# Two-layer transformer trunk: differential attention, pooling mixer, cross-attention, feed-forward

A Trainium2 kernel in Tile, and a series of changes to it. Each change is traced through the code, then its result is given.

The kernel keeps the token matrix in four SBUF tiles `X` and runs each layer's feed-forward, mixer and cross-attention phases over them, with a layer norm after each. Float32 products are made by `mm3`: ScalarE copies a high part, VectorE subtracts to get a low part, and TensorE adds three products in PSUM. Weights arrive by DMA in `raw` tiles and are split into `wh` and `wl` slots. `weave` interleaves two generators while the code is traced, so that one phase's matmuls fill the gaps of another. Dependencies and semaphores are derived from the tile accesses in code order, and `issue_after` and `queue_behind` add queue-order edges.

## The inputs

The reference program's inputs, by name, type and shape:

~~~text
x: float32 [1, 512, 1024]
mem: float32 [1, 256, 1024]
positions: int32 [1, 512]
ffn_w_in: float32 [2, 2, 1024, 5632]
ffn_w_out: float32 [2, 2, 2816, 1024]
ln_g: float32 [2, 4, 1024]
ln_b: float32 [2, 4, 1024]
da_w_qkv: float32 [1, 1024, 3072]
da_w_o: float32 [1, 1024, 1024]
da_lam_q: float32 [1, 2, 64]
da_lam_k: float32 [1, 2, 64]
da_subln_g: float32 [1, 128]
pool_w: float32 [1, 4, 256, 256]
pool_b: float32 [1, 4, 256]
pool_scale: float32 [1, 1024]
ret_w_qkvg: float32 [0, 1024, 6144]
ret_w_o: float32 [0, 2048, 1024]
xa_wq: float32 [2, 1024, 1024]
xa_wkv: float32 [2, 1024, 2048]
xa_wo: float32 [2, 1024, 1024]
~~~

## The kernel

This version passes the check below. Parts that the changes do not touch are left out, as marked.

~~~python
import math
from contextlib import ExitStack, contextmanager, nullcontext
import numpy as np
import concourse.bass as bass
import concourse.tile as tile
from concourse import mybir
F32 = mybir.dt.float32
F32R = mybir.dt.float32r
I32 = mybir.dt.int32
AF = mybir.ActivationFunctionType
ALU = mybir.AluOpType
AX = mybir.AxisListType
PSUM = bass.MemoryType.PSUM
P = 128
D = 1024
S = 512
NT = S // P
KC = D // P
DFF = 2816
FC = DFF // P
DEPTH = 2
MEM = 256
ALPHA = (2 * DEPTH) ** 0.25
EPS = 1e-5
DA_H = 8
DA_DK = 64
XA_H = 4
WINDOWS = (2, 4, 8, 16)
LAM_INIT = 0.8 - 0.6 * math.exp(-0.3 * 0)
NEG = -float(2.0**100)
BAND = P + 16
LEAD, GAP = 6000, 900
MAIN = (
# ... lines 34 to 38 left out
W = dict(
# ... lines 40 to 45 left out
STEPS = (
    ("mix", 0), ("mix", 1), ("mix", 2), ("turn", 0), ("mix", 3), ("turn", 1), ("last", 0),
    ("out", 0), ("turn", 2), ("out", 1), ("turn", 3), ("out", 2), ("out", 3),
)
SC_ORDER = (0, 1, 2, 3)
HALVES = (slice(0, DA_DK), slice(DA_DK, P))
FFN_TURNS = (((0, 1, 2), ()), ((3, 4), (0, 1)), ((5, 6), (2, 3)), ((7, 8), (4, 5)), ((9, 10), (6, 7)))
FFN_LAST = (8, 9, 10)
GATES = {"xa": (0, 1)}
LAST = ((0, 0), (0, 1), (1, 0), (1, 1), (0, 2), (1, 2), (0, 3), (1, 3))
TURNS = ((1, 2), (0, 3))
APART, ROUND, LINE = {"ffn": 64, "da": 448, "pool": 64}, 512, 480
INV_FREQ_BITS = (
    0x3F800000, 0x3F3FF911, 0x3F0FF59A, 0x3ED7E89B, 0x3EA1E89B, 0x3E72D423, 0x3E361887, 0x3E088D77,
    0x3DCCCCCD, 0x3D99940D, 0x3D6655C2, 0x3D2CBA15, 0x3D0186E3, 0x3CC2434F, 0x3C91AD39, 0x3C5A7BF2,
    0x3C23D70A, 0x3BF5B9B0, 0x3BB8449C, 0x3B8A2E77, 0x3B4F3E38, 0x3B1B690D, 0x3AE91528, 0x3AAEC98E,
# ... lines 62 to 90 left out
WAIT = object()
def drain(units):
    for _ in units:
        pass
def few(units, n):
    for _ in range(n):
        next(units, None)
class Trunk:
    def __init__(self, tc, a, out, upto=8):
        self.tc, self.nc, self.a, self.out, self.upto = tc, tc.nc, a, out, upto
        self.side, self.late, self.gates = [], [], []
        self.ln_next_gb, self.kv_bufs = None, 8
        self.apart = APART["ffn"]
    def warm(self, tile, bank, n):
        for _ in range(n):
            self.nc.tensor.matmul(bank, tile[:, :P], tile[:, P:], start=True, stop=True)
    def split(self, hi, lo, src):
        return (
            self.nc.scalar.copy(hi, src),
            self.nc.vector.tensor_sub(lo, src, hi.bitcast(F32)),
        )
    def split_scaled(self, hi, lo, src, scale):
        self.nc.scalar.activation(hi, src, AF.Copy, scale=scale)
        self.nc.vector.scalar_tensor_tensor(
            lo, src, scale, hi.bitcast(F32), ALU.mult, ALU.subtract
        )
    def act(self, tag, shape=(P, S), dtype=F32R):
        return self.phase[tag].tile(list(shape), dtype, tag=tag, name=tag, bufs=self.bufs[tag])
    def pair(self, tag, shape=(P, S)):
        return self.act(tag, shape), self.act(tag, shape)
    def pool(self, name, **k):
        return self.tc.tile_pool(name=name, bufs=1, reuse_waits="tile", **k)
    def pad(self, ctx, nbytes):
        if nbytes:
            pool = ctx.enter_context(self.pool("pad"))
            pool.tile([P, nbytes // 4], F32, tag="pad", name="pad")
    def to_x(self, ctx):
        self.pad(ctx, ROUND - self.apart)
    def to_w(self, ctx):
        self.pad(ctx, self.apart)
    @contextmanager
    def phase_pool(self, gain, spare, **bufs):
        self.gain, self.spare, self.bufs, self.phase = gain, spare, bufs, {}
        with ExitStack() as ctx:
            for t in bufs:
                if t == "_x":
                    self.to_x(ctx)
                elif t == "_w":
                    self.to_w(ctx)
                else:
                    self.phase[t] = self.stage.get(t) or ctx.enter_context(self.pool(t))
            yield
    @contextmanager
    def stage_pools(self, w, raw, order):
        with ExitStack() as ctx:
            self.stage = {}
            for n in order:
                if n == "wh" == order[0]:
                    self.to_w(ctx)
                if n == "mem":
                    self.to_x(ctx)
                self.stage[n] = ctx.enter_context(self.pool(n))
            self.banks = {n: ctx.enter_context(self.pool(n, space=PSUM)) for n in ("px", "py", "yz")}
            self.w_bufs, self.raw_bufs, self.aux_turn = w, raw, 0
            self.raw_rows = 2 if raw == dict(raw=4) else 4
            yield
    def raw_tile(self, shape, tag="raw"):
        return self.stage[tag].tile([P] + list(shape), F32, tag=tag, name=tag, bufs=self.raw_bufs[tag])
    def mm(self, name):
        return self.mmp.tile([P, S], F32, tag="mm", name=name)
    def aux(self, name, tag=None):
        if tag is None:
            tag = list(self.banks)[self.aux_turn % 3]
            self.aux_turn += 1
        return self.banks[tag].tile([P, S], F32, tag=tag, name=name, bufs=2)
    def small(self, tag, shape=(P, 2)):
        return self.smallp.tile(list(shape), F32, tag=tag, name=tag)
    def tmp(self, tag, shape=(P, S)):
        return self.act(tag, shape, F32)
    def mm3(self, out, w, x, start, stop, again=False):
        mm = self.nc.tensor.matmul
        self.first_mm = mm(out, w[0], x[0], start=start, stop=False, skip_group_check=again)
        mm(out, w[0], x[1], start=False, stop=False, skip_group_check=again)
        self.last_mm = mm(out, w[1], x[0], start=False, stop=stop, skip_group_check=again)
        return 3 * max(107, out.shape[-1] * 0.42)
    def weave(self, main, side, gap, lead=0):
        self.clock, credit, weight = 0, -lead, 1.0
        for ns in main:
            ns = ns or 0
            self.clock += ns
            credit += ns
            while credit >= gap * weight:
                credit -= gap * weight
                weight = next(side, WAIT)
                if weight is WAIT:
                    credit, weight = 0, 1.0
                weight = weight or 1.0
        self.clock = float("inf")
        drain(side)
    def raw(self, shape, src):
        t = self.raw_tile(shape)
        self.nc.sync.dma_start(t, src)
        return t
    def raw_cols(self, w, c0, width=256):
        raw = self.raw_tile((8, 256))
        self.last_load = self.nc.sync.dma_start(
            raw[:, :, :width], w[:, c0 : c0 + width].rearrange("(k p) n -> p k n", p=P)
        )
        return raw
    def split_weights(self, hi, lo, src):
        if not self.gates:
            return self.split(hi, lo, src)
        gate = self.gates.pop(0)
        act, dve = self.turned if gate == NT and not self.late else self.ends[min(gate, NT - 1)]
        with self.tc.issue_after(act.ins):
            self.nc.scalar.copy(hi, src)
        with self.tc.issue_after(dve.ins):
            self.nc.vector.tensor_sub(lo, src, hi.bitcast(F32))
    def hl(self, shape):
        return (
            self.stage["wh"].tile(shape, F32R, tag="wh", name="wh", bufs=self.w_bufs),
            self.stage["wl"].tile(shape, F32R, tag="wl", name="wl", bufs=self.w_bufs),
        )
    def cols(self, raw, j):
        w = self.hl([P, 8, P])
        self.split_weights(w[0], w[1], raw[:, :, j * P : (j + 1) * P])
        return w
    def cols_rope(self, c0, wait=False):
        nc = self.nc
        w = self.hl([P, 8, P])
# ... lines 221 to 223 left out
        nc.scalar.copy(hi, src)
        with self.tc.issue_after(self.turned[1].ins) if wait else nullcontext():
            for q in range(2):
                self.last_low = nc.vector.tensor_sub(
# ... lines 228 to 230 left out
    def wide(self, raw):
# ... lines 232 to 236 left out
        return got
    def rows(self, w, k0, kn, c0, homes=None):
        got = []
        for k in range(0, kn, self.raw_rows):
# ... lines 241 to 270 left out
    def load_gains(self, layer, i):
        got = [self.tmp(tag, (P, D)) for tag in self.gain]
        for t, n in zip(got, ("ln_g", "ln_b")):
            self.nc.sync.dma_start(t, self.a[n][layer, i][None].to_broadcast([P, D]))
        return got
    def begin_ln(self, layer, i, scale):
        self.ln_scale, self.ln_at = scale, (layer, i)
        self.ln_gb = self.load_gains(layer, i) if self.ln_next_gb is None else self.ln_next_gb
        self.ln_next_gb = None
        self.ends = []
        self.ln_next = ("pool" if layer else "da", "xa", "ffn", "ffn")[i]
        self.next_gates = GATES.get(self.ln_next, ())
        self.ln_sums = [
            self.smallp.tile([P, 2], F32, tag=f"sums{t}", name="sums", bufs=1) for t in range(NT)
        ]
        self.last_ln = layer * 4 + i + 1 == self.upto
        self.make_xt = not self.last_ln and self.ln_next != "pool"
        if self.make_xt:
            self.new_xt()
    def ln_add(self, t, half, scale, ps):
        X = self.X[t][:, half * S : (half + 1) * S]
# ... lines 292 to 294 left out
    def ln_token(self, t):
# ... lines 296 to 310 left out
        for i, c in enumerate(cols):
            begin = nc.vector.scalar_tensor_tensor(y[i], X[:, c], mean, g[i], ALU.add, ALU.mult)
        for i, c in enumerate(cols):
            end = nc.vector.scalar_tensor_tensor(X[:, c], y[i], rstd, b[i], ALU.mult, ALU.add)
            if self.last_ln:
                nc.sync.dma_start(self.out[t * P : (t + 1) * P, c], X[:, c])
        self.ends.append((square, end))
        self.begins = square, begin
        if t == NT - 1:
            self.gates = list(self.next_gates)
        if self.make_xt:
            self.late.append(t)
    def last_summed(self, c0, ps):
        nc, X, n = self.nc, self.X[NT - 1], ps.shape[-1]
        x = X[:, c0 : c0 + n]
        if c0 == 0:
# ... lines 327 to 362 left out
        for y, c in zip(self.end_y, halves):
            nc.vector.scalar_tensor_tensor(X[:, c], y, e["var"], b[:, c], ALU.mult, ALU.add)
            nc.sync.dma_start(self.out[(NT - 1) * P :, c], X[:, c])
    def summed(self, half, t, scale, ps):
        self.ln_add(t, half, scale, ps)
        if self.late and (half, t) in TURNS:
            self.turn_late(len(self.late) - 1)
        if half:
            self.ln_token(t)
    def turn_late(self, wait=0):
        while self.late[wait:]:
            t = self.late.pop(0)
            for half in range(2):
                self.turn(t, half)
    def new_xt(self):
        self.xh = [self.xtp.tile([P, 4, S], F32R, tag="xh", name="xh") for _ in range(2)]
        self.xl = [self.xtp.tile([P, 4, S], F32R, tag="xl", name="xl") for _ in range(2)]
        self.factors = self.factor_views()
    def turn(self, t, half, tag="px"):
        bank = tag if "ra" in self.stage else self.turn_banks and self.turn_banks[half]
        pt = self.aux("pt", bank).rearrange("p (c n) -> p c n", c=4)
# ... lines 384 to 394 left out
    def queue_behind(self, ins, first):
        info = mybir.DependencyInfo(mybir.DependencyClass.NoSync, mybir.DependencyReason.DATA)
        self.tc.add_manual_dep(ins.ins, first.ins.name, info, reason="queue_behind")
    def behind(self):
        return self.tc.issue_after(self.last_mm.ins)
    @contextmanager
    def after(self, group):
        with ExitStack() as ctx:
            for i in group:
                ctx.enter_context(self.tc.issue_after(i.ins))
            yield
    def transpose4(self, pt, blocks):
        self.turns = [self.nc.tensor.transpose(pt[:, j], b, self.ident) for j, b in enumerate(blocks)]
        self.last_turn = self.turns[-1]
    def to_tokens(self, parts, w, k0, kn, first, last, scale, homes=(None, None), ready=None):
        nc = self.nc
        ws, order = [None, None], LAST if last else sorted(LAST)
        self.sum_begins, self.sum_ends = [], []
        early = order[:3] if ready else ()
        def weights(half):
            if ws[half] is None:
                ws[half] = self.rows(w, k0, kn, half * S, homes[half])
        def some(ps, half, t, ks):
            o = slice(t * P, (t + 1) * P)
            for k in ks:
                h = parts[k]
                ns = self.mm3(
                    ps, (h[0][:, o], h[1][:, o]), ws[half][k], k == 0, k == kn - 1, bool(early)
                )
                if k == 0:
                    self.sum_begins.append(self.first_mm)
                yield ns
        if early:
            out_turns = self.turns
            sums = [self.mm("ps"), self.mm("ps"), self.aux("ps", "px")]
            for n, (half, t) in enumerate(early):
                weights(half)
                yield from some(sums[n], half, t, range(ready - (n == 2)))
            for turn in out_turns:
                self.queue_behind(turn, self.last_mm)
            yield from some(sums[2], *early[2], (ready - 1,))
        for n, (half, t) in enumerate(order):
            c = slice(half * S, (half + 1) * S)
            weights(half)
            if n < len(early):
                ps = sums[n]
                yield from some(ps, half, t, range(ready, kn))
            else:
                ps = self.mm("ps")
                yield from some(ps, half, t, range(kn))
            self.sum_ends.append(self.last_mm)
            if last:
                self.summed(half, t, scale if first else 1.0, ps)
            else:
                X = self.X[t][:, c]
                nc.vector.scalar_tensor_tensor(
                    X, X, scale if first else 1.0, ps, ALU.mult, ALU.add
                )
                yield None
    def ffn(self, layer, j, ln, beside=()):
        w_in, w_out = self.a["ffn_w_in"][layer, j], self.a["ffn_w_out"][layer, j]
        self.seven_of, self.factors = {}, self.factor_tiles()
        nc, n, beside = self.nc, len(FFN_TURNS), iter(beside)
        at_start = bool(self.load_rest)
        downs = {i: self.down(d, w_out, 2.0 * ALPHA if i == 1 else 1.0) for i, (_, d) in enumerate(FFN_TURNS) if d}
        def start(turn):
            ups = FFN_TURNS[turn][0]
            early = (2, 1, 1) if turn == 0 else (0, 0)
            rest = self.load_rest.pop if turn == 0 and at_start else lambda: lambda: None
            got = [self.up(w_in, u, lane, early[lane], rest() if lane == 0 else None) for lane, u in enumerate(ups)]
            for lane, g in enumerate(got):
                next(g)
# ... lines 467 to 498 left out
        if at_start:
            next(works[0])
            for w in (works[1], second, second, works[1], works[2], works[2], works[0]):
                with self.behind():
                    next(w)
        else:
            for w in (second, *works[1:], second, downs[1]):
                next(w)
        for turn in range(n):
            behind = turn == n - 1
            for step in range(1 if turn == 0 else 0, 9 if behind else 7):
                if turn == 0 and (step == 3 or step == 2 and at_start):
                    next(second)
                if step == 4:
                    if behind:
                        coming = [self.plain_down(w_out, layer, j, ln, beside)]
                    else:
                        coming = start(turn + 1)
                        if at_start and turn == 0:
                            with self.tc.issue_after(self.last_load.ins):
# ... lines 519 to 540 left out
    def factor_tiles(self):
        new = lambda: [self.act("xe", (P, 4, 2 * P)) for _ in range(3)]
        return self.factor_views() + list(zip(new(), new()))
    def second_factors(self):
        nc, F, H = self.nc, self.factors, 2 * P
        s1, a21, a11, a12 = (self.tmp("hb", (P, 4, H)) for i in range(4))
        s2 = self.tmp("sr", (P, 4, H))
        def sums():
            for r, (hi, lo) in zip((a11, a12), F):
                nc.vector.tensor_tensor(r, hi.bitcast(F32), lo.bitcast(F32), ALU.add)
# ... lines 551 to 585 left out
    def up(self, w, u, lane, early, between):
# ... lines 587 to 594 left out
        def more(t, *block):
            nc.gpsimd.dma_start(t, source(*block), accum_op=ALU.add)
        def operand(raw, *behind):
            v = self.hl([P, 4, H])
            with self.after([act for act, _ in behind]):
                hi = nc.scalar.copy(v[0], raw)
            with self.after([dve for _, dve in behind]):
                lo = nc.vector.tensor_sub(v[1], raw, v[0].bitcast(F32))
            splits.append((hi, lo))
            return v
        def product(ps, v, a, start=False, passes=False):
            if passes or between and start and a == 0:
                by_passes(ps, v, a)
                return
            x = self.factors[a]
            for j in range(2):
                o = slice(j * P, (j + 1) * P)
                for k in range(4):
                    self.mm3(
                        ps[:, j], (v[0][:, k, o], v[1][:, k, o]), (x[0][:, k], x[1][:, k]),
                        start and j == k == 0, j == 1 and k == 3, True,
                    )
# ... lines 617 to 653 left out
        else:
            product(x, v, 0, True, third and at_start)
        p1 = sp()
        nc.scalar.copy(p1, x)
        yield
        y = bank(self.aux("y", yz))
        with self.tc.high_priority() if not v2 and not at_start else nullcontext():
            v2 = v2 or operand(rc, *((self.made_parts,) if third and at_start else ()))
        with self.behind() if at_start else nullcontext():
            if early > 1 and not at_start:
                wide = v2[0][:, :2].rearrange("p k n -> p (k n)")
                for _ in range(2):
                    nc.tensor.matmul(
                        y.rearrange("p j n -> p (j n)"), v2[0][:, 0, :P], wide, start=True, stop=True
                    )
            product(y, v2, 1, True, lane != 1 and at_start)
# ... lines 670 to 720 left out
        elif third:
            self.waiting = u, hr
        else:
            self.seven_of[u] = self.seven(hr)
        yield
    def seven(self, hr):
        nc, H = self.nc, 2 * P
        a11, a12, a21, a22 = hr[:, 0, :H], hr[:, 1, :H], hr[:, 0, H:], hr[:, 1, H:]
# ... lines 729 to 739 left out
    def down(self, pairs, w, scale):
# ... lines 741 to 743 left out
        def load(i, c, half):
            t = self.tmp(f"b{i}", (P, 2, S))
            nc.sync.dma_start(t, rows[:, c - 1, :, (half - 1) * S : half * S])
            return t
        b11, b21, b12, b22 = load(1, 1, 1), load(2, 2, 1), load(3, 1, 2), load(4, 2, 2)
        yield
        hs = [self.seven_of[u] for u in pairs]
        def operand(raw):
            t = self.hl([P, 2, S])
            self.split(t[0], t[1], raw)
            return [(t[0][:, i], t[1][:, i]) for i in range(2)]
        def more(t, x):
            nc.vector.tensor_tensor(t, t, x, ALU.add)
        def product(ps, b, a, ws, start=False):
            o = slice(b * P, (b + 1) * P)
            for k in range(2):
                h, l = hs[k][a]
                self.mm3(ps, (h[:, o], l[:, o]), ws[k], start and k == 0, k == 1, not start)
        started = set()
        def add(ps, t, half):
            X = self.X[t][:, half * S : (half + 1) * S]
            by = 1.0 if (t, half) in started else scale
            started.add((t, half))
            op = ALU.subtract if half else ALU.add
            nc.vector.scalar_tensor_tensor(X, X, by, ps, ALU.mult, op)
        B = range(2)
# ... lines 770 to 813 left out
    def plain_down(self, w, layer, j, ln, beside):
        tiles = [[self.raw_tile((2, S), t) for t in ("ra", "ra", "rc")]]
        tiles.append([self.tmp(t, (P, 2, S)) for t in ("b4", "b3", "b2")])
        for half in range(2):
            for t, u in zip(tiles[half], FFN_LAST):
                src = w[u * 2 * P : (u + 1) * 2 * P, half * S : (half + 1) * S]
                self.nc.sync.dma_start(t, src.rearrange("(c p) n -> p c n", p=P))
        yield
        ws = [[], []]
        def operand(half, k):
            t = tiles[half][k]
            if half == 0:
                v = self.hl([P, 2, S])
            elif k < 2:
                v = self.pair("hb", (P, 2, S))
            else:
                v = [[self.act("ha") for c in range(2)] for _ in range(2)]
                for c in range(2):
                    self.split(v[0][c], v[1][c], t[:, c])
                ws[half].append(v)
                return
            self.split(v[0], v[1], t)
            ws[half].append([[x[:, c] for c in range(2)] for x in v])
        def product(ps, half, t, k, n=slice(0, S)):
            o = slice(t * P, (t + 1) * P)
            for c in range(2):
                h = [x[:, c, o] for x in self.seven_of[FFN_LAST[k]]]
                self.mm3(ps, h, [x[c][:, n] for x in ws[half][k]], k == c == 0, k == 2 and c == 1)
        operand(0, 0)
        yield
        sums = []
        for n, (half, t) in enumerate(LAST):
            if n == 2:
                if (layer, j) == (1, 0):
                    self.pool_bands()
                self.begin_ln(layer, ln, 2.0)
                for k in (1, 2):
                    operand(0, k)
                for tok in range(2):
                    for k in (1, 2):
                        product(sums[tok], 0, tok, k)
                    self.summed(0, tok, 1.0, sums[tok])
            ps = self.aux("ps", ("yz", "py")[n % 2])
            if n < 2:
                sums.append(ps)
                product(ps, half, t, 0)
                yield
                continue
            for k in range(3):
                if t == 0:
                    operand(half, k)
            if self.last_ln and t == NT - 1:
                parts = [(ps, slice(0, S))]
                if half:
                    parts = [(ps[:, : 2 * P], slice(0, 2 * P))]
                    parts.append((self.aux("ps", "yz")[:, : 2 * P], slice(2 * P, S)))
                for out, cols in parts:
                    for k in range(3):
# ... lines 872 to 881 left out
    def rope_tables(self):
# ... lines 883 to 888 left out
        V = nc.vector
# ... lines 890 to 893 left out
        M = float(1.5 * 2**23)
        def rounded(dst, src, by):
            V.tensor_scalar(dst, src, float(np.float32(by)), M, ALU.mult, ALU.add)
            yield
# ... lines 898 to 929 left out
    def lam(self):
# ... lines 931 to 936 left out
        d = self.ropep.tile([P, 2], F32, name="lam_d")
        nc.vector.tensor_reduce(d, lq, AX.X, ALU.add)
        nc.scalar.activation(d, d, AF.Exp)
        n = self.ropep.tile([P, 1], F32, name="nlam")
        nc.vector.tensor_sub(n, d[:, 0:1], d[:, 1:2])
        nc.vector.tensor_scalar(n, n, LAM_INIT, -1.0, ALU.add, ALU.mult)
        return n
    def raw_block(self, src):
        raw = self.raw_tile((4, 256))
        home = raw.rearrange("p a b -> p (a b)").rearrange("p (k n) -> p k n", k=src.shape[1])
        self.nc.sync.dma_start(home, src)
        return raw
# ... lines 949 to 1129 left out
    def diff_attention(self, layer, ln):
        self.mask = self.act("mask", (P, S), mybir.dt.bfloat16)
        self.nc.gpsimd.memset(self.mask[:, : S - P], 0.0)
        self.nc.gpsimd.tensor_copy(self.mask[:, S - P :], self.maskr)
        self.heads, self.oT = [], [None] * DA_H
        self.weave(self.da_main(), self.da_side(), GAP)
        self.begin_ln(layer, ln, 1.0)
        home = lambda tag: lambda: self.pair(tag)
        values = lambda: [t[:, i] for t in [self.act("v", (P, 2, S))] for i in range(2)]
        homes = [[home("qk")] * 4, [home("low"), home("low"), values, values]]
        self.turn_banks = "px", "py"
        drain(self.to_tokens(self.oT[4:], self.a["da_w_o"][0], 4, 4, False, True, ALPHA, homes, 3))
    def pool_bands(self):
        nc, L = self.nc, self.layerp
        braw = self.tmp("hb", (P, 4, 2, BAND))
        nc.sync.dma_start(braw, self.a["band"])
        self.bandh, self.bandf = (L.tile([P, 4, BAND], F32R, name=n) for n in ("bandh", "bandf"))
        self.bandl = L.tile([P, 4, 16], F32R, name="bandl")
        nc.scalar.copy(self.bandh, braw[:, :, 0])
        nc.scalar.copy(self.bandf, braw[:, :, 1])
        nc.vector.tensor_sub(
            self.bandl, braw[:, :, 1, :16], self.bandf[:, :, :16].bitcast(F32)
        )
    def pool_loads(self):
        nc = self.nc
        w = self.a["pool_w"][0].rearrange("g k n -> (g k) n")
        self.pool_w = self.tmp("pw", (P, KC, 256))
        nc.sync.dma_start(self.pool_w, w.rearrange("(k p) n -> p k n", p=P))
    def pool_bias(self):
        nc = self.nc
        rows, self.pool_rows = self.a["pool_b"].rearrange("l g c -> l (g c)"), []
        for half in range(2):
            c = slice(half * S, (half + 1) * S)
            sc, bs = self.tmp("p"), self.tmp("p")
            nc.sync.dma_start(sc, self.a["pool_scale"][:, c].to_broadcast([P, S]))
            nc.sync.dma_start(bs, rows[:, c].to_broadcast([P, S]))
            nc.scalar.mul(bs, bs, 1.0 / ALPHA)
            nc.gpsimd.tensor_tensor(bs, bs, sc, ALU.mult)
            self.pool_rows.append((sc, bs))
    def pool_weights(self):
# ... lines 1170 to 1172 left out
                r = self.pool_w[:, 4 * half + 2 * g : 4 * half + 2 * g + 2]
                f = sc[:, None, g * 256 : (g + 1) * 256].to_broadcast([P, 2, 256])
                nc.vector.tensor_tensor(r, r, f, ALU.mult)
        for t in range(NT):
            for half, (sc, bs) in enumerate(self.pool_rows):
                x = self.X[t][:, half * S : (half + 1) * S]
                nc.gpsimd.tensor_tensor(x, x, bs, ALU.add)
    def pool_mixer(self, layer, ln):
        nc = self.nc
        bandh, bandf, bandl = self.bandh, self.bandf, self.bandl
        self.new_xt()
        xs = [[], []]
        for t in range(NT):
            for half in range(2):
                j = 2 * (t % 2) + half
                x = self.xh[t // 2][:, j], self.xl[t // 2][:, j]
                self.x_split = self.split(x[0], x[1], self.X[t][:, half * S : (half + 1) * S])
                xs[half].append(x)
        pooled = []
        mm = nc.tensor.matmul
        yield
        for c in range(KC):
            if c == 1:
                with self.tc.issue_after(split[1].ins):
                    self.pool_weights()
            g = c // 2
            half, o = c // 4, slice((c % 4) * P, (c % 4 + 1) * P)
            pp = self.aux("pp")
            with self.behind():
                for t in range(NT):
                    xh, xl = (x[:, o] for x in xs[half][t])
                    n = BAND if t < NT - 1 else P
                    out = pp[:, t * P : t * P + n]
                    m = (bandf if t == 0 else bandh)[:, g, :n]
                    mm(out, xh, m, start=t == 0, stop=False, skip_group_check=True)
                    if t == 0:
                        m0 = bandl[:, g]
                        mm(out[:, :16], xh, m0, start=False, stop=False, skip_group_check=True)
                    mm(out, xl, m, start=False, stop=t == NT - 1, skip_group_check=True)
            q = self.pair("pooled")
            split = self.split(q[0], q[1], pp)
            pooled.append(q)
            yield
        wg = self.wide(self.pool_w)
        self.begin_ln(layer, ln, 1.0)
        for t in range(NT):
            o = slice(t * P, (t + 1) * P)
            for half in range(2):
                ps = self.aux("ps")
                for j in range(2):
                    g = half * 2 + j
                    for k in range(2):
                        q = pooled[2 * g + k]
                        self.mm3(
                            ps[:, j * 256 : (j + 1) * 256],
                            (q[0][:, o], q[1][:, o]),
                            wg[2 * g + k],
                            k == 0,
                            k == 1,
                        )
                self.ln_add(t, half, ALPHA, ps)
                yield
            self.turn_late()
            with self.tc.high_priority() if t > 2 else nullcontext():
                self.ln_token(t)
    def load_memory(self, tag=None):
        nc = self.nc
        src = self.a["mem"][0].rearrange("(m p) (h d) -> p m h d", p=P, h=2)
        if tag:
            raw = [[self.tmp(tag) for h in range(2)] for m in range(2)]
            for m in range(2):
                for h in range(2):
                    nc.sync.dma_start(raw[m][h], src[:, m, h])
        else:
            t = self.xtp.tile([P, 2, 2, S], F32, tag="xh", name="memraw")
            nc.sync.dma_start(t, src)
            raw = [[t[:, m, h] for h in range(2)] for m in range(2)]
        chunks = range(0, KC, 2)
        home = lambda c: self.stage["late" if tag and c > 2 else "mem"]
        mem = lambda c, n: home(c).tile([P, 2, MEM], F32R, name=f"mem{c}{n}")
        tiles = {c: (mem(c, "h"), mem(c, "l")) for c in chunks}
        begins, ends = self.sum_begins, self.sum_ends
        place = {4: (2, "yz"), 6: (3, "yz"), 0: (4, "yz"), 2: (5, "yz")}
        self.mem_order = (4, 5, 6, 7, 0, 1, 2, 3) if tag else tuple(range(KC))
        self.memT = [None] * KC
        for c in (4, 6, 0, 2) if tag else chunks:
            n, bank = place[c] if tag else (None, None)
            pt = self.aux("pt", bank) if tag else self.aux("pt", "px") if c % 4 else self.mm("pt")
            pt = pt.rearrange("p (c m n) -> p c m n", c=2, m=2)
            if n is not None:
                where = self.tc.issue_after(ends[n].ins)
            else:
                where = nullcontext() if tag else self.tc.issue_after(self.amid.ins)
            with where:
                for i in range(2):
                    for m in range(2):
                        o = (c + i) % 4 * P
                        turned = self.nc.tensor.transpose(
                            pt[:, i, m], raw[m][c // 4][:, o : o + P], self.ident
                        )
            if n is not None:
                self.queue_behind(begins[n + 1], turned)
            t = tiles[c]
            self.split(t[0], t[1], pt.rearrange("p c m n -> p c (m n)"))
            self.memT[c : c + 2] = [(t[0][:, i], t[1][:, i]) for i in range(2)]
        if tag and LINE < 480:
            self.stage["mem"].tile([P, (480 - LINE) // 4], F32, name="mempad")
    def xa_kv(self, w, h):
        kt = self.keys.pop(0) if self.keys else (yield from self.xa_k(w, h))
        return kt, (yield from self.xa_v(w, h))
    def xa_k(self, w, h, raw=None, then=None, turn=True):
        rk = raw or self.raw_cols(w, h * 256)
        ps = self.mm("pk").rearrange("p (c n) -> p c n", c=2)
        for j in range(2):
            with self.tc.high_priority() if then else self.after(self.x_split if raw else ()):
                wk = self.cols(rk, j)
            if then and j == 1:
                then()
            for n, k in enumerate(self.mem_order):
                yield self.mm3(
                    ps[:, j], (wk[0][:, k], wk[1][:, k]), self.memT[k], n == 0, n == KC - 1
                )
        kt = self.kv_tiles((P, 2, MEM))
        if turn:
            self.turn_late()
        with nullcontext() if turn else self.tc.high_priority():
            self.split(kt[0], kt[1], ps)
        return kt
    def kv_tiles(self, shape):
        return tuple(
            self.kvp.tile(list(shape), F32R, tag="kv", name="kv", bufs=self.kv_bufs) for _ in range(2)
        )
    def xa_v(self, w, h, raw=None):
        wv = self.wide(raw or self.raw_cols(w, D + h * 256))
        ps = self.mm("pv").rearrange("p (m n) -> p m n", m=2)
        for m in range(2):
            o = slice(m * P, (m + 1) * P)
            for n, k in enumerate(self.mem_order):
                mt = self.memT[k]
                with self.behind() if h == m == n == 0 and not raw else nullcontext():
                    ns = self.mm3(ps[:, m], (mt[0][:, o], mt[1][:, o]), wv[k], n == 0, n == KC - 1)
                yield ns
        v = self.kv_tiles((P, 2, MEM))
        self.split(v[0], v[1], ps)
        return v
    def xa_head(self, qs, kt, v):
        nc = self.nc
        pT = [self.pair("pT") for _ in range(2)]
# ... lines 1321 to 1352 left out
        for c in range(2):
            e = slice(c * P, (c + 1) * P)
            po = self.aux("xo")
            for m in range(2):
                self.mm3(po, (v[0][:, m, e], v[1][:, m, e]), pT[m], m == 0, m == 1)
            o = self.pair("oT")
            self.split(o[0], o[1], po)
            self.oT.append(o)
            yield
    def early_kv(self, layer, ln, heads, raws):
        w, keys = self.a["xa_wkv"][layer], {}
        def load_more():
            keys[1] = self.raw_cols(w, 256)
            with self.tc.issue_after(self.last_load.ins):
                self.pool_loads()
                self.ln_next_gb = self.load_gains(layer, ln)
        for h in range(heads):
            kt = yield from self.xa_k(w, h, keys.get(h, raws[0]), load_more if h == 0 else None)
            self.kv.append((kt, (yield from self.xa_v(w, h, raws[1] if h == 0 else None))))
        self.keys.append((yield from self.xa_k(w, heads, turn=False)))
    def xa_main(self, layer):
        wq, wkv = self.a["xa_wq"][layer], self.a["xa_wkv"][layer]
        early = len(self.kv)
        for h in range(XA_H):
            if h >= len(self.kv):
                self.kv.append((yield from self.xa_kv(wkv, h)))
            kt, v = self.kv[h]
            raw = self.raw_cols(wq, h * 256)
# ... lines 1381 to 1383 left out
            for p in ((0, 2 * P), (2 * P, S)) if self.late else ((0, S),):
                for c in range(2):
# ... lines 1386 to 1389 left out
                    if c == 0:
                        self.turn_late(max(len(self.late) - 1, 0))
            for c in range(2):
                q = self.pair("q")
                self.split_scaled(q[0], q[1], ps[c], (D // XA_H) ** -0.5)
                qs.append(q)
            self.heads.append((self.clock, (qs, kt, v)))
            if 0 < early and h + early < XA_H:
                self.kv.append((yield from self.xa_kv(wkv, h + early)))
        yield from self.to_tokens(self.oT, self.a["xa_wo"][layer], 0, 4, True, False, ALPHA)
    def xa_side(self):
        for h in range(XA_H):
            while h >= len(self.heads) or self.clock < self.heads[h][0] + 3000:
                yield WAIT
            yield from self.xa_head(*self.heads[h][1])
    def cross_attention(self, layer, ln):
        bufs = dict(q=8, _w=0, oT=10, gb=2) if layer == 0 else dict(q=8, oT=10, gb=2)
# ... lines 1407 to 1419 left out
        else:
            with self.later, self.phase_pool(("gb", "gb"), "p", pT=6, p=4, _x=0, **bufs):
                self.xa(layer, ln)
    def xa(self, layer, ln):
        self.heads, self.oT = [], []
        self.weave(self.xa_main(layer), self.xa_side(), 2500)
# ... lines 1426 to 1429 left out
    def run(self):
        tc, nc, a = self.tc, self.nc, self.a
        with ExitStack() as ctx:
            pool = lambda name, bufs, **k: ctx.enter_context(tc.tile_pool(name=name, bufs=bufs, **k))
            self.constp = pool("const", 1)
            self.tokp = pool("tok", 1)
            self.smallp = pool("small", 4)
            self.pad(ctx, (LINE - 160) % ROUND)
            self.xtp = pool("xt", 2)
            self.mmp = pool("mm", 2, space=PSUM)
            c = lambda shape, name, dt=F32: self.constp.tile(shape, dt, name=name)
            self.X = [self.tokp.tile([P, D], F32, name=f"X{t}") for t in range(NT)]
            def load_x(t, c=slice(0, D)):
                return nc.sync.dma_start(self.X[t][:, c], a["x"][0, t * P : (t + 1) * P, c])
            self.ident = c([P, P], "ident")
            nc.sync.dma_start(self.ident, a["ident"])
            load_half = lambda half: [load_x(t, slice(half * S, (half + 1) * S)) for t in range(2)]
            first = load_half(0)
            def second_half():
                info = mybir.DependencyInfo(mybir.DependencyClass.Sync, mybir.DependencyReason.DATA)
                self.tc.add_manual_dep(load_half(1)[0].ins, first[0].ins.name, info, reason="second_half")
# ... lines 1451 to 1460 left out
    def side_pool(self, name):
        self.side.append(self.pool(name, side="right"))
        return self.side[-1].__enter__()
    def close_side(self):
        self.side.pop().__exit__(None, None, None)
    def ffn_pools(self):
        self.apart = APART["ffn"]
        return self.stage_pools(4, dict(ra=4, rc=3), ("wh", "wl", "ra", "rc"))
    def other_pools(self, order=("wh", "wl", "raw"), raw=2):
        return self.stage_pools(5, dict(raw=raw), order)
    def ffn_phase(self, **more):
        bufs = dict(b1=1, b3=1, b2=1, b4=1, _x=0, xe=6, hb=4, sp=4, ha=4, sr=1, hr=3)
        return self.phase_pool(("hr", "sr"), "sp", **bufs, **more)
    def ffn_first(self, layer, ln):
        with self.ffn_pools():
            if layer == 0:
                self.ropep = self.side_pool("rope")
                with self.ffn_phase():
                    self.ffn(layer, 0, ln, self.da_constants())
            else:
                self.layerp = self.side_pool("pool")
                with self.ffn_phase():
                    self.ffn(layer, 0, ln)
# ... lines 1484 to 1486 left out
    def mixer(self, layer, ln):
# ... lines 1488 to 1493 left out
        else:
            self.later = ExitStack()
            self.later.enter_context(self.stage_pools(4, dict(raw=2), ("wh", "wl", "mem", "p", "raw")))
            self.to_w(self.later)
            self.kvp = self.later.enter_context(self.pool("kv"))
            bufs = dict(p=4, pw=1, gb=2, _x=0, pooled=16, sq=1)
            with self.phase_pool(("gb", "gb"), "sq", **bufs):
                side = self.pool_mixer(layer, ln)
                with self.tc.high_priority():
                    self.load_memory()
                w = self.a["xa_wkv"][layer]
                raws = [self.raw_cols(w, c) for c in (0, D)]
                self.pool_bias()
                next(side)
                self.kv, self.keys, self.kv_bufs = [], [], 10
                self.weave(self.early_kv(layer, ln, 2, raws), side, 850, 8500)
            self.close_side()
    def da_constants(self):
        nc, a = self.nc, self.a
        c = lambda shape, name, dt=F32: self.ropep.tile(shape, dt, name=name)
# ... lines 1514 to 1526 left out
_INS = [
# ... lines 1528 to 1531 left out
def kernel(**inputs):
# ... lines 1533 to 1538 left out
    for name, a in given.items():
        a = np.ascontiguousarray(a)
        arrays[f"in_{name}_dram"] = a
        aps[name] = nc.dram_tensor(
            f"in_{name}_dram", a.shape, mybir.dt.from_np(a.dtype), kind="ExternalInput"
        ).ap()
    out = nc.dram_tensor("out_0_dram", (1, S, D), F32, kind="ExternalOutput").ap()
# ... lines 1546 to 1550 left out
~~~

## The check

Each version is built for the chip and then run in the instruction-level simulator with its race detector on. The run must end, and the outputs must be finite and agree with the reference within bounds. A version can fail by a data race (a PSUM bank conflict among them), a semaphore race, a deadlock, NaN or inf, wrong values, a read of memory that it has not written, or a refusal by the build. The simulator fills memory that was never written with NaN and refuses most reads of bytes that still belong to an earlier tile. Tile gives a tile its slot at its first write; tiles of one tag take their slots in the order in which the code first writes them, while other ready work may be reordered; a deadlock over slots is found when the kernel is built.

## Change 1, to the kernel above

~~~diff
--- before.py
+++ after.py
@@ -52,6 +52,7 @@
 FFN_TURNS = (((0, 1, 2), ()), ((3, 4), (0, 1)), ((5, 6), (2, 3)), ((7, 8), (4, 5)), ((9, 10), (6, 7)))
 FFN_LAST = (8, 9, 10)
 GATES = {"xa": (0, 1)}
+KEEP = 0
 LAST = ((0, 0), (0, 1), (1, 0), (1, 1), (0, 2), (1, 2), (0, 3), (1, 3))
 TURNS = ((1, 2), (0, 3))
 APART, ROUND, LINE = {"ffn": 64, "da": 448, "pool": 64}, 512, 480
@@ -1235,43 +1236,48 @@
             self.turn_late()
             with self.tc.high_priority() if t > 2 else nullcontext():
                 self.ln_token(t)
-    def load_memory(self, tag=None):
+    def keep_memory(self):
+        self.kept = {}
+        for c, pair in self.mem_tiles.items():
+            self.kept[c] = []
+            for t, n in zip(pair, "hl"):
+                home = self.dramp.tile([P, 2 * MEM], F32, name=f"kept{c}{n}")
+                self.nc.sync.dma_start(home, t.rearrange("p c n -> p (c n)").bitcast(F32))
+                self.kept[c].append(home)
+    def kept_memory(self):
+        self.mem_order, self.memT = tuple(range(KC)), []
+        for c in range(0, KC, 2):
+            pair = []
+            for n, home in zip("hl", self.kept[c]):
+                t = self.stage["mem"].tile([P, 2, MEM], F32R, name=f"mem{c}{n}")
+                self.nc.sync.dma_start(t.rearrange("p c n -> p (c n)").bitcast(F32), home)
+                pair.append(t)
+            self.memT += [(pair[0][:, i], pair[1][:, i]) for i in range(2)]
+    def load_memory(self, tag):
         nc = self.nc
         src = self.a["mem"][0].rearrange("(m p) (h d) -> p m h d", p=P, h=2)
-        if tag:
-            raw = [[self.tmp(tag) for h in range(2)] for m in range(2)]
-            for m in range(2):
-                for h in range(2):
-                    nc.sync.dma_start(raw[m][h], src[:, m, h])
-        else:
-            t = self.xtp.tile([P, 2, 2, S], F32, tag="xh", name="memraw")
-            nc.sync.dma_start(t, src)
-            raw = [[t[:, m, h] for h in range(2)] for m in range(2)]
+        raw = [[self.tmp(tag) for h in range(2)] for m in range(2)]
+        for m in range(2):
+            for h in range(2):
+                nc.sync.dma_start(raw[m][h], src[:, m, h])
         chunks = range(0, KC, 2)
-        home = lambda c: self.stage["late" if tag and c > 2 else "mem"]
+        home = lambda c: self.stage["late" if c > 2 else "mem"]
         mem = lambda c, n: home(c).tile([P, 2, MEM], F32R, name=f"mem{c}{n}")
-        tiles = {c: (mem(c, "h"), mem(c, "l")) for c in chunks}
+        self.mem_tiles = tiles = {c: (mem(c, "h"), mem(c, "l")) for c in chunks}
         begins, ends = self.sum_begins, self.sum_ends
-        place = {4: (2, "yz"), 6: (3, "yz"), 0: (4, "yz"), 2: (5, "yz")}
-        self.mem_order = (4, 5, 6, 7, 0, 1, 2, 3) if tag else tuple(range(KC))
+        place = {4: 2, 6: 3, 0: 4, 2: 5}
+        self.mem_order = (4, 5, 6, 7, 0, 1, 2, 3)
         self.memT = [None] * KC
-        for c in (4, 6, 0, 2) if tag else chunks:
-            n, bank = place[c] if tag else (None, None)
-            pt = self.aux("pt", bank) if tag else self.aux("pt", "px") if c % 4 else self.mm("pt")
-            pt = pt.rearrange("p (c m n) -> p c m n", c=2, m=2)
-            if n is not None:
-                where = self.tc.issue_after(ends[n].ins)
-            else:
-                where = nullcontext() if tag else self.tc.issue_after(self.amid.ins)
-            with where:
+        for c, n in place.items():
+            pt = self.aux("pt", "yz").rearrange("p (c m n) -> p c m n", c=2, m=2)
+            with self.tc.issue_after(ends[n].ins):
                 for i in range(2):
                     for m in range(2):
                         o = (c + i) % 4 * P
                         turned = self.nc.tensor.transpose(
                             pt[:, i, m], raw[m][c // 4][:, o : o + P], self.ident
                         )
-            if n is not None:
-                self.queue_behind(begins[n + 1], turned)
+            self.queue_behind(begins[n + 1], turned)
             t = tiles[c]
             self.split(t[0], t[1], pt.rearrange("p c m n -> p c (m n)"))
             self.memT[c : c + 2] = [(t[0][:, i], t[1][:, i]) for i in range(2)]
@@ -1394,6 +1400,8 @@
                 self.split_scaled(q[0], q[1], ps[c], (D // XA_H) ** -0.5)
                 qs.append(q)
             self.heads.append((self.clock, (qs, kt, v)))
+            if layer == 0 and h == KEEP:
+                self.keep_memory()
             if 0 < early and h + early < XA_H:
                 self.kv.append((yield from self.xa_kv(wkv, h + early)))
         yield from self.to_tokens(self.oT, self.a["xa_wo"][layer], 0, 4, True, False, ALPHA)
@@ -1437,6 +1445,7 @@
             self.pad(ctx, (LINE - 160) % ROUND)
             self.xtp = pool("xt", 2)
             self.mmp = pool("mm", 2, space=PSUM)
+            self.dramp = pool("kept", 1, space=bass.MemoryType.DRAM)
             c = lambda shape, name, dt=F32: self.constp.tile(shape, dt, name=name)
             self.X = [self.tokp.tile([P, D], F32, name=f"X{t}") for t in range(NT)]
             def load_x(t, c=slice(0, D)):
@@ -1500,7 +1509,7 @@
             with self.phase_pool(("gb", "gb"), "sq", **bufs):
                 side = self.pool_mixer(layer, ln)
                 with self.tc.high_priority():
-                    self.load_memory()
+                    self.kept_memory()
                 w = self.a["xa_wkv"][layer]
                 raws = [self.raw_cols(w, c) for c in (0, D)]
                 self.pool_bias()
~~~

The change stores layer 0's split memory tiles in DRAM through `keep_memory` and has layer 1 load them back with `kept_memory` instead of transposing and splitting the memory again. Two things are to be checked: whether `keep_memory` reads every tile of `mem_tiles` after its split and before its bytes are reused, and whether `kept_memory` returns the same F32R bits in the order `mem_order` and `memT` assume.

`load_memory` binds `self.mem_tiles` and then fills its four pairs with `self.split(t[0], t[1], ...)`. `keep_memory` walks that same dictionary, so its eight `dma_start` calls are coded after the eight tile writes. Each call reads one tile, so the tracked read-after-write makes it wait for that tile's split. It also becomes one of the accessors on which the tile's release depends, so the bytes pass on only after the store. The names `kept{c}{n}` give eight separate DRAM tags, and no store overwrites another. The homes are pool tiles too, so the tracked accesses make each load in `kept_memory` wait for the store into its home.

Both transfers view a tile as `p (c n)`, 512 columns, with `bitcast(F32)` on the SBUF side. The Trainium skill, "DMA: Bandwidth & Descriptors", says that a float32r destination always casts and that casts belong to GpSimd. Here both sides are F32, so `nc.sync` copies bits. `self.kept[c]` is filled high then low and read by `zip("hl", ...)` in that order. `memT` grows by two for `c` = 0, 2, 4, 6, so `memT[k]` holds chunk `k`, and `mem_order` is 0 to 7. The source `self.a["mem"][0]` does not depend on the layer, so layer 1 receives the values that it needs.

Verdict: it passes the check.

Result: the version passed the check.

## Change 2, on top of change 1

~~~diff
--- before.py
+++ after.py
@@ -658,8 +658,7 @@
         nc.scalar.copy(p1, x)
         yield
         y = bank(self.aux("y", yz))
-        with self.tc.high_priority() if not v2 and not at_start else nullcontext():
-            v2 = v2 or operand(rc, *((self.made_parts,) if third and at_start else ()))
+        v2 = v2 or operand(rc, *((self.made_parts,) if third and at_start else ()))
         with self.behind() if at_start else nullcontext():
             if early > 1 and not at_start:
                 wide = v2[0][:, :2].rearrange("p k n -> p (k n)")
@@ -1281,7 +1280,7 @@
             t = tiles[c]
             self.split(t[0], t[1], pt.rearrange("p c m n -> p c (m n)"))
             self.memT[c : c + 2] = [(t[0][:, i], t[1][:, i]) for i in range(2)]
-        if tag and LINE < 480:
+        if LINE < 480:
             self.stage["mem"].tile([P, (480 - LINE) // 4], F32, name="mempad")
     def xa_kv(self, w, h):
         kt = self.keys.pop(0) if self.keys else (yield from self.xa_k(w, h))
~~~

The change removes the `high_priority` context around the second operand `v2` in `up` and drops the test of `tag` before the `mempad` tile. Two things are to be checked: whether the `wh` and `wl` slots still pass from operand to operand without a cyclic wait when `v2` is split at ordinary priority, and whether the `mempad` branch is taken in the same cases as before.

In `up`, `operand(rc, ...)` takes a pair from `hl`, writes `v[0]` on ScalarE and `v[1]` on VectorE, and `product(y, v2, 1, ...)` reads both. The diff keeps these calls, their arguments and their place; only the priority of the two splits changes. Priority chooses among ready instructions. In every tag, `wh` and `wl` with four slots each here included, first writes stay in code order, so a free slot has one possible taker, the next tile of its tag. Any other ready instruction takes nothing from that taker and can only bring releases nearer. A ready instruction therefore stays ready, and every priority ends with the same set of scheduled instructions. Tags and dependency edges equal those of the version it starts from, which builds, so no cyclic wait is added.

`LINE` is 480, set in the line that begins `APART, ROUND, LINE =`. `LINE < 480` is false, and so is `tag and LINE < 480` for every `tag`. Neither form makes a `mempad` tile, and the bytes of the `mem` pool lie where they lay.

Verdict: it passes the check.

Result: the version passed the check.

## Change 3, on top of change 1

~~~diff
--- before.py
+++ after.py
@@ -100,7 +100,7 @@
     def __init__(self, tc, a, out, upto=8):
         self.tc, self.nc, self.a, self.out, self.upto = tc, tc.nc, a, out, upto
         self.side, self.late, self.gates = [], [], []
-        self.ln_next_gb, self.kv_bufs = None, 8
+        self.ln_next_gb, self.kv_bufs, self.hl_next = None, 8, []
         self.apart = APART["ffn"]
     def warm(self, tile, bank, n):
         for _ in range(n):
@@ -208,6 +208,8 @@
         with self.tc.issue_after(dve.ins):
             self.nc.vector.tensor_sub(lo, src, hi.bitcast(F32))
     def hl(self, shape):
+        if self.hl_next:
+            return self.hl_next.pop(0)
         return (
             self.stage["wh"].tile(shape, F32R, tag="wh", name="wh", bufs=self.w_bufs),
             self.stage["wl"].tile(shape, F32R, tag="wl", name="wl", bufs=self.w_bufs),
@@ -833,7 +835,7 @@
                     self.split(v[0][c], v[1][c], t[:, c])
                 ws[half].append(v)
                 return
-            self.split(v[0], v[1], t)
+            self.second = self.split(v[0], v[1], t)[1]
             ws[half].append([[x[:, c] for c in range(2)] for x in v])
         def product(ps, half, t, k, n=slice(0, S)):
             o = slice(t * P, (t + 1) * P)
@@ -850,10 +852,14 @@
                 self.begin_ln(layer, ln, 2.0)
                 for k in (1, 2):
                     operand(0, k)
+                ahead = (layer, j) == (1, 0)
+                if ahead:
+                    operand(1, 0)
                 for tok in range(2):
                     for k in (1, 2):
                         product(sums[tok], 0, tok, k)
-                    self.summed(0, tok, 1.0, sums[tok])
+                    with self.tc.issue_after(self.second.ins) if ahead else nullcontext():
+                        self.summed(0, tok, 1.0, sums[tok])
             ps = self.aux("ps", ("yz", "py")[n % 2])
             if n < 2:
                 sums.append(ps)
@@ -861,7 +867,7 @@
                 yield
                 continue
             for k in range(3):
-                if t == 0:
+                if t == 0 and len(ws[half]) == k:
                     operand(half, k)
             if self.last_ln and t == NT - 1:
                 parts = [(ps, slice(0, S))]
@@ -1177,7 +1183,7 @@
         for t in range(NT):
             for half, (sc, bs) in enumerate(self.pool_rows):
                 x = self.X[t][:, half * S : (half + 1) * S]
-                nc.gpsimd.tensor_tensor(x, x, bs, ALU.add)
+                nc.gpsimd.dma_start(x, bs, accum_op=ALU.add)
     def pool_mixer(self, layer, ln):
         nc = self.nc
         bandh, bandf, bandl = self.bandh, self.bandf, self.bandl
@@ -1281,7 +1287,7 @@
             t = tiles[c]
             self.split(t[0], t[1], pt.rearrange("p c m n -> p c (m n)"))
             self.memT[c : c + 2] = [(t[0][:, i], t[1][:, i]) for i in range(2)]
-        if tag and LINE < 480:
+        if LINE < 480:
             self.stage["mem"].tile([P, (480 - LINE) // 4], F32, name="mempad")
     def xa_kv(self, w, h):
         kt = self.keys.pop(0) if self.keys else (yield from self.xa_k(w, h))
@@ -1367,6 +1373,8 @@
             yield
     def early_kv(self, layer, ln, heads, raws):
         w, keys = self.a["xa_wkv"][layer], {}
+        t = self.xtp.tile([P, 2, 8, P], F32R, tag="xh", name="early")
+        self.hl_next = [(t[:, 0], t[:, 1])]
         def load_more():
             keys[1] = self.raw_cols(w, 256)
             with self.tc.issue_after(self.last_load.ins):
~~~

The change puts `early_kv`'s first weight pair in an `xh` tile through `hl_next`, splits `operand(1, 0)` earlier, and adds the pool bias by accumulating DMA. Two things are to be checked: whether the `xh` slot for `early` is released by readers that do not queue behind matmuls using `early`, and whether each accumulating DMA falls between the `x_split` reads and the `ln_add` of its `X` half.

Tag `xh` has two slots, from `pool("xt", 2)`. `next(side)` runs before `weave`, and there `new_xt` and the eight `x_split` splits fill both slots with `self.xh`. `early` is first written later, by the split in `cols(rk, 0)`, so it needs one of these two tiles released. Their readers include the `pp` matmuls, traced under `with self.behind()`, which queues them after `self.last_mm`.

`weave` starts with a lead of 8500 and a gap of 850. Each 256-column `mm3` yields 322.56, so 29 products are traced before the first `pp`: 16 in `xa_k` and 13 in `xa_v`. `last_mm` then writes `pv`, a tile of tag `mm`. Within that tag `pk` is first written before `pv`, and that first write is the product that reads `early`. So `early` waits for an `xh` slot, the slot for the `pp` matmuls, these for the `pv` product, that for `pk`, and `pk` for `early`.

`pool_weights` is coded after the `x_split` reads and before `ln_add`, so tracked accesses order each accumulating DMA between them. The slot circle alone stops the build.

Verdict: it deadlocks.

Result: the version deadlocked.

~~~text
DeadlockException: Deadlock detected!
Tile early_15570 (needed by I-15572, InstTensorCopy from kernel.py::110) is waiting for a slot of tag 'xh' of pool 'xt' (bufs=2); all of that tag's slots are held by xh_15550, xh_15551.
Tile wh_15810 (needed by I-15812, InstTensorCopy from kernel.py::110) is waiting for a slot of tag 'wh' (without tag= or offset=, a tile's tag is its name) of pool 'wh' (bufs=4); all of that tag's slots are held by wh_15598, wh_15638, wh_15642, wh_15740.
Tile raw_15884 (needed by I-15885, InstDMACopy from kernel.py::197) is waiting for a slot of tag 'raw' (without tag= or offset=, a tile's tag is its name) of pool 'raw' (bufs=2); all of that tag's slots are held by raw_15534, raw_15602.
If the tiles on a line above must be live at the same time, raise bufs= for their tag or give some of them another tag.
[cut]
~~~

## Change 4, to the kernel above

~~~diff
--- before.py
+++ after.py
@@ -51,7 +51,7 @@
 HALVES = (slice(0, DA_DK), slice(DA_DK, P))
 FFN_TURNS = (((0, 1, 2), ()), ((3, 4), (0, 1)), ((5, 6), (2, 3)), ((7, 8), (4, 5)), ((9, 10), (6, 7)))
 FFN_LAST = (8, 9, 10)
-GATES = {"xa": (0, 1)}
+GATES = {"xa": (1, 2)}
 LAST = ((0, 0), (0, 1), (1, 0), (1, 1), (0, 2), (1, 2), (0, 3), (1, 3))
 TURNS = ((1, 2), (0, 3))
 APART, ROUND, LINE = {"ffn": 64, "da": 448, "pool": 64}, 512, 480
~~~

The change makes the two gated weight splits before cross-attention issue after the layer-norm instructions of tokens 1 and 2 instead of tokens 0 and 1. Two things are to be checked: whether the `self.ends[1]` and `self.ends[2]` instructions can issue without waiting on anything the gated splits produce, and whether the `wh`, `wl` and `raw` slots held by the later splits leave no earlier work waiting on them.

`ln_token` appends `(square, end)` per token and sets `self.gates = list(self.next_gates)` only when `t == NT - 1`. All four entries of `self.ends` are therefore coded before a split can pop a gate. Gates 1 and 2 differ from `NT`, so `split_weights` takes `self.ends[1]` and `self.ends[2]`. Data edges run from earlier code to later code, away from these norms. With a tag, `load_memory` adds edges the other way: `begins[3]`, `begins[4]` and `begins[5]`, sums of tokens 1 and 2 in `LAST`, stand behind memory transposes. Layer 1 calls it without a tag and gets no such edges. Those transposes wait on `sum_ends`, and their banks are emptied by `self.split`, which pops no gate. Nothing the gated splits write feeds them.

`wh`, `wl` and `raw` tiles are first written in code order within each tag. A weight coded before the gated pair gets its slot before they get theirs, so a slot they keep longer is wanted only by weights coded after them. Those weights feed matmuls coded later than the norm. Once the `square` and `end` instructions of tokens 1 and 2 have issued, both splits proceed and their slots pass on.

Verdict: it passes the check.

Result: the version passed the check.
